# A change to a kernel

A Trainium2 kernel in raw Bass. Each change is traced through the code before it is run; then its result is given, and at the end why.

## The inputs

From the reference program:

~~~python
D_MODEL = 1024
BATCH = 1
SEQ = 512
DEPTH = 2
MIX_W = 768
XATT_HEADS = 4
XATT_DH = 64
XATT_W = XATT_HEADS * XATT_DH
MEM_LEN = 256
CONV_K = 3
ML_HEADS = 6
ML_DH = MIX_W // ML_HEADS
CHUNK = 128
D_IN_CONV = 3 * MIX_W + XATT_W
D_IN_MLSTM = 4 * MIX_W + 2 * ML_HEADS + XATT_W
N_CONV = (DEPTH + 1) // 2
N_MLSTM = DEPTH // 2
N_EXPERTS = 32
N_GROUPS = 8
EXPERTS_PER_GROUP = N_EXPERTS // N_GROUPS
TOP_K = 2
D_FF = 512
MOE_BLOCK = 128
ALPHA = (2.0 * DEPTH) ** 0.25
BETA = (8.0 * DEPTH) ** -0.25
LN_EPS = 1e-5
kernel_name = "hybrid_conv_mlstm_xattn_moe_deepnorm"
_drawn_inputs = setup_inputs
def setup_inputs(seed: int = 0) -> dict:
    key = jax.random.key(seed)
    ks = jax.random.split(key, 20)
    f32 = jnp.float32
    nrm = lambda k, s, sc: jax.random.normal(k, s, f32) * sc
    gate_i = nrm(ks[5], (N_MLSTM, ML_HEADS), 0.1)
    gate_f = jax.random.uniform(ks[6], (N_MLSTM, ML_HEADS), f32, 3.0, 6.0)
    return {
        "x": nrm(ks[0], (BATCH, SEQ, D_MODEL), 1.0),
        "mem": nrm(ks[1], (BATCH, MEM_LEN, D_MODEL), 1.0),
        "conv_w_in": nrm(ks[2], (N_CONV, D_MODEL, D_IN_CONV), D_MODEL ** -0.5),
        "conv_w": nrm(ks[3], (N_CONV, CONV_K, MIX_W), CONV_K ** -0.5),
        "mlstm_w_in": nrm(ks[4], (N_MLSTM, D_MODEL, D_IN_MLSTM), D_MODEL ** -0.5),
        "mlstm_gate_b": jnp.concatenate([gate_i, gate_f], axis=-1),
        "mlstm_norm_g": 1.0 + nrm(ks[7], (N_MLSTM, MIX_W), 0.02),
        "w_kv_mem": nrm(ks[8], (DEPTH, D_MODEL, 2 * XATT_W), D_MODEL ** -0.5),
        "w_out": nrm(ks[9], (DEPTH, MIX_W + XATT_W, D_MODEL), (MIX_W + XATT_W) ** -0.5 * BETA),
        "ln1_g": 1.0 + nrm(ks[10], (DEPTH, D_MODEL), 0.02),
        "ln1_b": nrm(ks[11], (DEPTH, D_MODEL), 0.02),
        "ln2_g": 1.0 + nrm(ks[12], (DEPTH, D_MODEL), 0.02),
        "ln2_b": nrm(ks[13], (DEPTH, D_MODEL), 0.02),
        "router_w": nrm(ks[14], (D_MODEL, N_EXPERTS), D_MODEL ** -0.5),
        "router_b": nrm(ks[15], (N_EXPERTS,), 0.01),
        "w_gate": nrm(ks[16], (DEPTH, N_EXPERTS, D_MODEL, D_FF), D_MODEL ** -0.5),
        "w_up": nrm(ks[17], (DEPTH, N_EXPERTS, D_MODEL, D_FF), D_MODEL ** -0.5),
        "w_down": nrm(ks[18], (DEPTH, N_EXPERTS, D_FF, D_MODEL), D_FF ** -0.5 * BETA),
    }
def setup_inputs(seed=0):
    import zlib
    import numpy as np
    out = dict(_drawn_inputs(seed))
    spreads = {}
    factors = {'mlstm_norm_g': 3.743}
    for name, (base, spread) in spreads.items():
        noise = np.random.default_rng([zlib.crc32(name.encode()), seed]).standard_normal(out[name].shape)
        drawn = base * np.exp(spread * noise) if base else spread * noise
        out[name] = __import__('jax').numpy.asarray(drawn.astype(out[name].dtype))
    for name, factor in factors.items():
        out[name] = (out[name] * factor).astype(out[name].dtype)
    return out
~~~

## The kernel

This version passes the check below. Parts that the changes do not touch are left out, as marked.

~~~python
import concourse.bass as bass
from concourse import mybir
from contextlib import ExitStack
import itertools
F32 = mybir.dt.float32
F32R = mybir.dt.float32r
BF16 = mybir.dt.bfloat16
I32 = mybir.dt.int32
U32 = mybir.dt.uint32
ALU = mybir.AluOpType
ACT = mybir.ActivationFunctionType
AX = mybir.AxisListType
P = 128
D_MODEL = 1024
SEQ = 512
DEPTH = 2
# ... lines 17 to 25 left out
N_EXPERTS = 32
N_GROUPS = 8
PER_GROUP = N_EXPERTS // N_GROUPS
D_FF = 512
ALPHA = (2.0 * DEPTH) ** 0.25
LN_EPS = 1e-5
TT = SEQ // P
KT = D_MODEL // P
MT = MEM_LEN // P
BLK = 64
RING = 3
W_UNIT = 4096
W_EXP = 3 * W_UNIT
UNITS = 3 * RING + 1
STREAM = [("gu", 0, 0), ("gu", 0, 1)]
for _e in range(1, N_EXPERTS):
    STREAM += [("gu", _e, 0), ("gu", _e, 1), ("dn", _e - 1, 0)]
STREAM += [("dn", N_EXPERTS - 1, 0)]
SLOTS = 128
BIG = 1e30
SMALLS = 352
# ... lines 47 to 53 stand in the diff
    def bind(self, eng):
        self.eng = eng
    def then(self, ins):
        ins.then_inc(self.sem, 1)
        self.n += 1
        self.eng.wait_ge(self.sem, self.n)
def build_trunk(nc, x, xT_in, memT_in, conv_slabs, conv_qm, mlstm_w_in, smalls, w_kv_mem, w_out,
                ln1_g, ln1_b, ln2_g, ln2_b, w_pack, out):
    ctx = ExitStack()
    with ctx:
        phase_sems = []
        def sb(name, shape, dt=F32, at=ctx):
            return at.enter_context(nc.sbuf_tensor(name, shape, dt))
        def sem(name, at=ctx):
# ... lines 68 to 78 left out
        x_sb = sb("x_sb", [P, TT, D_MODEL])
# ... lines 80 to 83 left out
        before = sb("before", [P, P], BF16)
        ones_bf = sb("ones_bf", [P, P], BF16)
# ... lines 86 to 88 left out
        zero_bf = sb("zero_bf", [P, 1], BF16)
# ... lines 90 to 95 left out
        stats, mv = sb("stats", [P, TT, 2, 6]), sb("mv", [P, TT, 4])
# ... lines 97 to 113 left out
        bank = [ctx.enter_context(nc.psum_tensor(f"bank{i}", [P, 512], F32)) for i in range(8)]
# ... lines 115 to 130 left out
        in_mem2 = sem("in_mem2")
        in_kv_half = [in_kv[1], sem("in_kv1_values")]
        in_unit = [None] * DEPTH
        def place_of(kind, e, h=0):
            n = STREAM.index((kind, e, h))
            return PLACE[n % UNITS], n // UNITS
        def unit(i):
            if i == 3 * RING:
                return xT[:, :, :].rearrange("p k s -> p (k s)")
            return ring[:, i * W_UNIT:(i + 1) * W_UNIT]
# ... lines 141 to 143 left out
            return unit(i).rearrange("p (f c d) -> p f c d", f=2, c=2)
        def load_unit(eng, l, n):
# ... lines 146 to 159 stand in the diff
        class Attention:
            def __init__(self, tag, at, qmT, kT, v, probs, probsT, vec):
                self.qmT, self.kT, self.v, self.probs, self.probsT = qmT, kT, v, probs, probsT
                self.top, self.total, self.inv = vec
                self.scored, self.maxed, self.exped, self.normed, self.turned, self.copied, self.valued, self.out = (
                    sem(f"att_{n}_{tag}", at) for n in ("scored", "maxed", "exped", "normed", "turned", "copied",
# ... lines 166 to 169 left out
            def pe(self, pe, step, p):
# ... lines 171 to 179 left out
                elif step == "T":
                    pe.wait_ge(self.normed, 2 * p + 2)
# ... lines 182 to 197 left out
            def dve(self, dve, step, p):
                if step == "S":
# ... lines 200 to 210 left out
                    for j in range(2):
                        dve.wait_ge(self.exped, 2 * p + j + 1)
                        dve_chain.then(nc.vector.reciprocal(self.inv[:, 4 * j:4 * j + 4], self.total[:, 4 * j:4 * j + 4]))
                        nc.vector.tensor_tensor(self.probs[:, 4 * j:4 * j + 4, :], self.probs[:, 4 * j:4 * j + 4, :],
                                                self.inv[:, 4 * j:4 * j + 4].unsqueeze(2).broadcast_to([P, TT, MEM_LEN]),
                                                ALU.mult).then_inc(self.normed, 1)
# ... lines 217 to 249 left out
        def conv_blocks(ph, pad, onehot, ln_rows):
# ... lines 251 to 284 left out
            pieces = [st for st in units if st[0] in ("cg", "xin", "bg", "qm")]
# ... lines 286 to 588 left out
        def out_blocks(l, ph, mem_l, pad, ln_rows, conv, xgT0, ln2_rows, xturned, xcopied, stored, indexed):
            s = lambda n: sem(f"p1_{n}_{l}", ph)
# ... lines 591 to 599 left out
            slot1, idx_f, most = own("slot1", TT, N_GROUPS), own("idx_f", N_GROUPS), own("most", 3)
            turned_x = [pad[:, 1024 * i:1024 * (i + 1)].rearrange("p (k s) -> p k s", k=KT) for i in range(2)]
            first_rows = pad[:, 2048:2560].rearrange("p (t j r) -> p t j r", t=TT, j=2)
# ... lines 603 to 605 left out
            in_ln, a_done, b_done, half_summed, summed = s("in_ln"), s("a"), s("b"), s("half_summed"), s("summed")
            turned, copied, routed, scaled_logit, scored = s("turned"), s("copied"), s("routed"), s("logit"), s("scored")
# ... lines 608 to 614 stand in the diff
            second_bank = lambda t: bank[3] if t == TT - 1 else bank[4 + t % 2]
            logits_of = lambda t: bank[t % 2][:, 0:N_EXPERTS]
            strips_of = lambda t: bank[t % 2][:, P:2 * P]
            pos_of = lambda t: bank[t % 2][:, POS_AT:POS_AT + PICKED]
            totals = CODE_BANK[:, POS_AT:POS_AT + PICKED]
            def out_sp(sp):
                if conv:
                    conv["taps_done"](sp)
                for row, dst in ((ln1_g, ln_g), (ln1_b, ln_b)):
                    sp.dma_start(dst[:, :], row[l].unsqueeze(0).broadcast_to([P, D_MODEL])).then_inc(in_ln, 16)
# ... lines 625 to 632 left out
                for t in range(TT - 1):
# ... lines 634 to 636 left out
                    sp.wait_ge(normed, t + 1)
                    sp.dma_start(x1_dram[l].rearrange("(t p h) d -> p t (h d)", t=TT, h=2)[:, t, :],
                                 x_sb[:, t, :]).then_inc(stored, 16)
                sp.wait_ge(b_done, TT)
# ... lines 641 to 646 stand in the diff
                    (w_hi, w_lo), (h_hi, h_lo) = ((a[:, k, :] for a in w_half[n]), (a[:, k, t * P:(t + 1) * P] for a in h_half))
                    for i, (a, b) in enumerate(((h_hi, w_hi), (h_lo, w_hi), (h_hi, w_lo))):
# ... lines 649 to 652 left out
                def rests(t):
                    if t == 2:
                        pe.wait_ge(summed, 1)
                    else:
                        pe.wait_ge(half_summed, t + 1)
# ... lines 658 to 662 left out
                def mains(t, ks, parts):
# ... lines 664 to 667 left out
                    if ks[-1] == KT - 1:
                        last.then_inc(b_done if w_half[1][0] in parts else rests_read, 1)
                def second(t, ks):
# ... lines 671 to 674 left out
                    if ks[-1] == KT - 1:
                        last.then_inc(b_done, 1)
                def turn(t, b):
                    if b == 0:
                        pe.wait_ge(half_summed, t + 1)
                    else:
                        pe.wait_ge(summed, t + 1)
# ... lines 682 to 689 left out
                def may_route(t, b):
                    pe.wait_ge(copied, 2 * t + b + 1)
                    if b == 0 and t < 2:
                        pe.wait_ge(half_summed, t + 1)
                    elif b == 0:
                        pe.wait_ge(first_marked, 2 * t - 2)
# ... lines 696 to 712 left out
                def count(t):
                    pe.wait_ge(chosen, t + 1)
                    for q in range(t + 1):
# ... lines 716 to 737 stand in the diff
                    for _ in range(6):
                        nc.tensor.matmul(bank[7][:, :], ones_bf[:, :], zero_bf[:, :].broadcast_to([P, 512]), start=True, stop=True)
# ... lines 740 to 778 left out
                route_strips(2)
                mains(3, range(3, 5), (w_hi,))
# ... lines 781 to 800 stand in the diff
                    for g in range(N_GROUPS):
                        at = (g * TT + t) * CODES
                        last = nc.tensor.matmul(CODE_BANK[:, at:at + CODES], onehot[:, t, g, :], slot_code[:, t, :],
                                                start=True, stop=True)
                for q in range(TT):
                    last = nc.tensor.matmul(totals, ones_bf[:, :], taken[:, q, :], start=(q == 0), stop=(q == TT - 1))
                last.then_inc(coded, 1)
            def out_act(act):
                def turned_in(t, b):
# ... lines 810 to 812 left out
                    nc.scalar.copy(turned_x[t % 2][:, 4 * b:4 * b + 4, :],
                                   T_BANK[b][:, :].rearrange("p (k s) -> p k s", k=4)).then_inc(copied, 1)
                def sqrt_next():
                    nc.scalar.activation(spare[:, :], eps_col[:, :], ACT.Sqrt)
                def strips_in(t):
                    act.wait_ge(routed, 2 * t + 1)
                    nc.scalar.copy(strips[:, :], strips_of(t)).then_inc(strips_out, 1)
# ... lines 820 to 825 left out
                for k in range(KT if conv else 6):
# ... lines 827 to 830 left out
                    nc.scalar.copy(h_half[0][:, k, :], headsT[:, k, :]).then_inc(hi_ready, 1)
                act.wait_ge(in_w_out[l], 16)
                for k in range(KT):
                    nc.scalar.copy(w_half[1][0][:, k, :], w_raw[1][:, k, :]).then_inc(hi_ready, 1)
                sqrt_next()
                turned_in(0, 0)
                for t in range(TT):
# ... lines 838 to 841 left out
                    if t < TT - 1:
                        strips_in(t)
# ... lines 844 to 858 stand in the diff
                def residual(o, t, n, done):
                    half = x_sb[:, t, n * 512:(n + 1) * 512]
                    V.scalar_tensor_tensor(half, half, ALPHA, o[:, :], ALU.mult, ALU.add).then_inc(done, 1)
                def finish_sum(t):
                    xt, m = x_sb[:, t, :], mv[:, t, :]
                    dve.wait_ge(b_done, t + 1)
                    residual(second_bank(t), t, 1, summed)
                    dve.wait_ge(summed, t + 1)
                    then(V.bn_stats(stats[:, t, 1, :], xt[:, 512:1024]))
                    V.bn_aggr(m[:, 0:2], stats[:, t, :, :]).then_inc(var_ready, 1)
# ... lines 869 to 874 left out
                def scale(t, z=slice(0, D_MODEL)):
                    V.scalar_tensor_tensor(x_sb[:, t, z], x_sb[:, t, z], mv[:, t, 2:3], ln_b[:, z], ALU.mult, ALU.add
                                           ).then_inc(normed, 1)
                def scale_logits(t):
# ... lines 879 to 882 left out
                    V.scalar_tensor_tensor(logit[:, :], logits_of(t), mv[:, t, 2:3],
                                           shares[:, 1, :], ALU.mult, ALU.add).then_inc(scaled_logit, 1)
# ... lines 885 to 903 left out
                def place(t):
# ... lines 905 to 908 left out
                    V.tensor_tensor(first_rows[:, t, :, :], pos1[:, t, 0:2].unsqueeze(2).broadcast_to([P, 2, BLK]),
                                    row1_of_block[:, :].unsqueeze(1).broadcast_to([P, 2, BLK]), ALU.is_equal).then_inc(first_marked, 1)
                    V.scalar_tensor_tensor(slot1[:, t, :], pos[:, N_EXPERTS:PICKED], 1.0, taken[:, t, N_EXPERTS:PICKED], ALU.add, ALU.mult
                                           ).then_inc(first_marked, 1)
# ... lines 913 to 926 left out
                V.tensor_reduce(part_shares[:, :, :], gw[:, :, :, :].rearrange("p m k e -> p m e k"), AX.X, ALU.add).then_inc(gw_ready, 1)
# ... lines 928 to 934 left out
                V.scalar_tensor_tensor(gw[:, 0, :, :], shares[:, 0, :].unsqueeze(1).broadcast_to([P, KT, N_EXPERTS]), -1.0 / D_MODEL,
                                       gw[:, 0, :, :], ALU.mult, ALU.add).then_inc(gw_ready, 1)
                for t in range(TT):
                    dve.wait_ge(half_summed, t + 1)
# ... lines 939 to 967 left out
                dve.wait_ge(first_marked, 2 * TT)
                for t in range(TT):
                    V.tensor_reduce(slot_code[:, t, 2:CODES], pos1[:, t, :].rearrange("p (g j) -> p j g", j=PER_GROUP), AX.X, ALU.max)
                    V.tensor_tensor(onehot[:, t, :, :], slot1[:, t, :].unsqueeze(2).broadcast_to([P, N_GROUPS, SLOTS]),
                                    row1_of_slot[:, :].unsqueeze(1).broadcast_to([P, N_GROUPS, SLOTS]),
                                    ALU.is_equal).then_inc(marked, 1)
                dve.wait_ge(coded, 1)
                codes = CODE_BANK[:, 0:N_GROUPS * TT * CODES].rearrange("p (g t c) -> p g t c", t=TT, c=CODES)
                then(V.tensor_reduce(idx_f[:, :], codes[:, :, :, 0:2], AX.XY, ALU.add))
                V.tensor_scalar(tok_of_slot[:, :], idx_f[:, :], -1.0, float(SEQ), ALU.mult, ALU.add).then_inc(indexed, 1)
                then(V.tensor_reduce(slot_pos[:, :, :], codes[:, :, :, 2:CODES].rearrange("p g t c -> p g c t"), AX.X, ALU.add))
                V.tensor_reduce(most[:, 0:1], totals[:, 0:N_EXPERTS], AX.X, ALU.max)
# ... lines 980 to 986 stand in the diff
            w = R0[:, 0:KT * slabs[0][1]].rearrange("p (k n) -> p k n", k=KT)
# ... lines 988 to 996 left out
        def expert_phase(l, mem_l):
            ph = ExitStack()
            ph.callback(end_phase)
            last_layer = l == DEPTH - 1
            with ph:
                s = lambda n: sem(f"{n}_{l}", ph)
# ... lines 1003 to 1020 left out
                picked, xturned, xcopied, gu_done, activated, hid_done = (
                    s("p2_" + n) for n in ("picked", "xturned", "xcopied", "gu_done", "activated", "hid_done"))
                hturned, hcopied, y_done, y_copied = (s("p2_" + n) for n in ("hturned", "hcopied", "y_done", "y_copied"))
                gates_split, gates_coded, gates_read, gated_ready, gturned, gcopied = (
                    s("p2_" + n) for n in ("gates_split", "gates_coded", "gates_read", "gated", "gturned", "gcopied"))
# ... lines 1026 to 1032 stand in the diff
                turned, copied, w1_hi = s("p3_turned"), s("p3_copied"), s("p3_w1_hi")
                kv_done, kv_copied = s("p3_kv_done"), s("p3_kv_copied")
                x2_split = s("p3_x2_split")
                X_BANK, H_BANK, GU_BANK, Y_BANK, ACC = bank[0], bank[1], bank[2:4], bank[4:6], bank[6:8]
                onehot, parts = mem_l["onehot"], mem_l["gate_parts"]
                x1_rows = x1_dram[l].rearrange("(s h) d -> s (h d)", h=2)
                to_rows = out[0] if last_layer else x2_dram
                LAST = N_EXPERTS - 1
                wkv = R2[:, 4096:8192].rearrange("p (h k n) -> p h k n", h=2, k=KT)
                memT = spent.rearrange("p (k m) -> p k m", k=KT)
                by_tile = lambda a, t, b: a[:, 4 * b:4 * b + 4, t * P:(t + 1) * P]
                turn_bank = lambda t, b: bank[(0, 6, 2, 4)[t] + b]
# ... lines 1045 to 1051 stand in the diff
                    def _(sp):
                        def unit_free(n):
                            kind, e, h = STREAM[n]
                            if kind == "gu":
                                sp.wait_ge(gu_done, 2 * e + h + 1)
                            else:
                                sp.wait_ge(y_done, e + 1)
                        def vacated(place):
                            unit_free(max(n for n in range(len(STREAM)) if PLACE[n % UNITS] == place))
                        if l == 0:
                            conv_sp(sp)
# ... lines 1063 to 1074 stand in the diff
                            at, _ = place_of("dn", e)
                            unit_free(len(STREAM) - 2 + i - UNITS)
                            for f, done in ((0, in_unit[l][at]), (1, last_dn[i])):
                                sp.dma_start(down_view(at)[:, f], w_pack[l, e, 2].rearrange("p (f c d) -> p f c d", f=2, c=2)[:, f]
                                             ).then_inc(done, 16)
                        if not last_layer:
# ... lines 1081 to 1084 left out
                            sp.dma_start(memT, memT_in.rearrange("p (k m) -> p k m", k=KT)).then_inc(in_mem2, 16)
# ... lines 1086 to 1090 left out
                        for i in range(3):
                            sp.wait_ge(scattered[i], 16 * len(range(i, N_GROUPS, 3)))
                        if not last_layer:
                            for t in range(TT):
                                sp.dma_start(x_sb[:, t, :], x2_dram[t * P:(t + 1) * P, :]).then_inc(back[t], 16)
# ... lines 1096 to 1098 left out
                    def _(pool):
# ... lines 1100 to 1110 left out
                        pool.wait_ge(xturned, 2)
                        for g in range(3):
                            gather(g)
                        pool.wait_ge(in_ln, 32)
                        for rows in (ln_g, ln_b):
# ... lines 1116 to 1121 stand in the diff
                                                         ).then_inc(scattered[g % 3], 16)
                            if g + 3 < N_GROUPS:
# ... lines 1124 to 1126 left out
                    def _(pe):
                        def turn_rows(k):
# ... lines 1129 to 1133 left out
                            pe.wait_ge(xcopied, k)
# ... lines 1135 to 1139 left out
                            last.then_inc(xturned, 1)
                        def gate_up(e, halves=(0, 1)):
                            if e >= 2:
                                pe.wait_ge(hid_done, e - 1)
                            for h in halves:
                                pe.wait_ge(xcopied, 2 * (e // 2) + h + 1)
                                unit_landed(pe, l, "gu", e, h)
                                gu = gate_up_view(place_of("gu", e, h)[0])
                                for c in range(4):
                                    for f in range(2):
# ... lines 1150 to 1161 stand in the diff
                            if e:
                                pe.wait_ge(hcopied, e)
# ... lines 1164 to 1177 left out
                        def down(e, halves=(0, 1)):
                            if halves == (1,):
                                pe.wait_ge(last_dn[e - LAST + 1], 16)
                            else:
                                unit_landed(pe, l, "dn", e)
                                pe.wait_ge(hcopied, e + 1)
                                if e >= 2:
                                    pe.wait_ge(y_copied, e - 1)
                            dn = down_view(place_of("dn", e)[0])
                            for f in halves:
                                for c in range(2):
                                    for n in range(2):
                                        last = nc.tensor.matmul(Y_BANK[e % 2][64 * n:64 * n + 64, :], hidT[e % 2][:, c, 64 * f:64 * f + 64],
                                                                dn[:, f, c, 512 * n:512 * n + 512],
                                                                start=(f == 0 and c == 0), stop=(f == 1 and c == 1))
                            if 1 in halves:
                                last.then_inc(y_done, 1)
                        def combine(e):
                            g, j = e // PER_GROUP, e % PER_GROUP
                            pe.wait_ge(y_copied, e + 1)
                            pe.wait_ge(gcopied, e // 2 + 1)
                            if e == 0:
# ... lines 1200 to 1209 stand in the diff
                            for g in groups:
                                for t in range(TT):
                                    at = (g * TT + t) * 3 * PER_GROUP
                                    last = nc.tensor.matmul(ACC[0][:, at:at + 3 * PER_GROUP], onehot[:, t, g, :],
                                                            parts[:, t, :, :].rearrange("p q j -> p (q j)"), start=True, stop=True)
                            if N_GROUPS - 1 in groups:
                                last.then_inc(gates_coded, 1)
# ... lines 1217 to 1254 left out
                        if not last_layer:
                            def turn_back(t):
                                pe.wait_ge(back[t], 16)
                                if t == 0:
                                    pe.wait_ge(acc_read, N_GROUPS)
# ... lines 1260 to 1267 left out
                            pe.wait_ge(in_mem2, 16)
# ... lines 1269 to 1282 left out
                            for _ in range(40):
                                nc.tensor.matmul(turn_bank(0, 0)[:, 0:P], ones_bf[:, :], ones_bf[:, :], start=True, stop=True)
                    @block.scalar
                    def _(act):
# ... lines 1287 to 1290 left out
                            nc.scalar.activation(hid[e % 2][:, :], GU_BANK[e % 2][:, 0:256], ACT.Silu).then_inc(activated, 1)
                        def put_out(e):
# ... lines 1293 to 1299 stand in the diff
                                                 bias=eps_col[:, :]).then_inc(std_ready, 1)
# ... lines 1301 to 1303 left out
                        out_act(act)
# ... lines 1305 to 1313 left out
                        if not last_layer:
                            for i in range(4):
                                act.wait_ge(kv_done, i + 1)
                                nc.scalar.copy((kmT if i < 2 else vm)[:, i % 2, :], bank[2 + i][:, 0:256]).then_inc(kv_copied, 1)
# ... lines 1318 to 1323 left out
                            for t in range(TT):
                                for b in range(2):
                                    act.wait_ge(turned, 2 * t + b + 1)
                                    nc.scalar.copy(by_tile(x2_half[0], t, b), in_bank(t, b)).then_inc(copied, 1)
                    @block.vector
                    def _(dve):
# ... lines 1330 to 1332 left out
                        def mark_rows(g):
                            if g == 0:
                                dve.wait_ge(stored, 16 * TT)
                                dve.wait_ge(xturned, 2)
                            if g >= 2:
                                dve.wait_ge(xturned, 4 * (g - 1))
# ... lines 1339 to 1349 left out
                        def copy_gates(q):
                            dve.wait_ge(gturned, q + 1)
                            dve.wait_ge(hturned, 2 * q + 2)
                            if q >= 2:
                                dve.wait_ge(combined, 2 * q - 2)
                            V.tensor_copy(gateT[q % 2], H_BANK[:, 2 * P:4 * P].rearrange("p (j r) -> p j r", j=2)).then_inc(gcopied, 1)
                        def rows_in(k):
                            q, h = k // 2, k % 2
                            dve.wait_ge(xturned, k + 1)
# ... lines 1359 to 1361 left out
                            V.tensor_copy(xgT[q % 2][:, 4 * h:4 * h + 4, :], o[:, :].rearrange("p (c r) -> p c r", c=4)).then_inc(xcopied, 1)
# ... lines 1363 to 1365 left out
                        def hidden_in(e):
                            dve.wait_ge(hturned, e + 1)
                            if e >= 2:
                                dve.wait_ge(y_done, e - 1)
# ... lines 1370 to 1382 stand in the diff
                            if g == 0:
                                dve.wait_ge(ln_spread, 2)
# ... lines 1385 to 1387 left out
                            V.scalar_tensor_tensor(x, x, m[:, 2:3], ln_b, ALU.mult, ALU.add).then_inc(normed, 1)
# ... lines 1389 to 1396 left out
                        dve.wait_ge(gates_coded, 1)
                        V.tensor_reduce(slot_gate[:, :, :], ACC[0][:, 0:N_GROUPS * TT * 3 * PER_GROUP].rearrange(
                            "p (g t j) -> p g j t", t=3 * TT, j=PER_GROUP), AX.X, ALU.add).then_inc(gates_read, 1)
                        dve.wait_ge(gates_read, 1)
# ... lines 1401 to 1407 left out
                        for e in range(2, N_EXPERTS):
# ... lines 1409 to 1416 left out
                            if j == 0 and g + 1 < N_GROUPS:
                                mark_rows(g + 1)
# ... lines 1419 to 1424 stand in the diff
                            for j in range(3):
                                V.memset(by_k(w1_half[0][0])[:, :, 32 * j + ML_HEADS:32 * j + 32].bitcast(F32), 0.0)
                            for i in range(W1_EARLY):
                                dve.wait_ge(w1_hi, i + 1)
                                for g, (part, of) in enumerate(first_slab_weights(i)):
# ... lines 1430 to 1438 left out
        def later_blocks(l, ph, x1_rows, to_rows, ln_g, ln_b, scattered, acc_read):
            s = lambda n: sem(f"later_{n}_{l}", ph)
# ... lines 1441 to 1452 left out
            gated_ready, xturned, xcopied, gu_done, activated, hid_done = (
                s(n) for n in ("gated", "xturned", "xcopied", "gu_done", "activated", "hid_done"))
            hturned, hcopied, y_done, y_copied, gturned, gcopied = (
                s(n) for n in ("hturned", "hcopied", "y_done", "y_copied", "gturned", "gcopied"))
            combined, added, in_gu1, in_dn1, gated_half, code_summed = (
                s(n) for n in ("combined", "added", "in_gu", "in_dn", "gated_half", "code_summed"))
            again, scaled, var_ready, std_ready, normed, put = (
# ... lines 1460 to 1479 left out
            def later_sp(sp):
                def before():
                    for i in range(3):
                        sp.wait_ge(scattered[i], 16 * len(range(i, N_GROUPS, 3)))
                    for t in range(TT):
                        sp.dma_start(x_sb[:, t, :], x1_rows[t * P:(t + 1) * P, :]).then_inc(again, 16)
                def step(e, n, b):
                    sp.wait_ge(y_done, n + 1)
                    for h, done in ((0, in_gu1), (1, in_gu1), (2, in_dn1)):
                        sp.dma_start(unit(3 + h), w_pack[l, bass.ds(e, 1), h].rearrange("o p x -> p (o x)")).then_inc(done, 16)
                def after():
                    for t in range(TT):
                        sp.wait_ge(normed, t + 1)
                        sp.dma_start(to_rows[t * P:(t + 1) * P, :], x_sb[:, t, :]).then_inc(put, 16)
                    sp.wait_ge(put, 16 * TT)
                turns(sp, step, before=before, after=after)
            def later_pool(pool):
                def step(e, n, b):
                    pool.wait_ge(xturned, n + 1)
                    pool.wait_ge(code_read, n + 1)
                    nc.gpsimd.tensor_tensor(rows_idx, idx, no_rows, ALU.add).then_inc(indexed, 1)
# ... lines 1501 to 1628 left out
        def mlstm_phase():
# ... lines 1630 to 1632 left out
            with ph:
# ... lines 1634 to 1681 left out
                pieces = [st for st in script if st[0] not in ("S", "T", "V", "cols")]
# ... lines 1683 to 1732 left out
                with nc.Block() as block:
                    @block.gpsimd
                    def _(pool):
# ... lines 1736 to 1743 left out
                    def _(sp):
# ... lines 1745 to 1759 left out
                    def _(pe):
# ... lines 1761 to 1822 left out
                    def _(act):
                        act_chain.bind(act)
                        then = act_chain.then
                        def take_out(m):
                            what, n, b, _ = results[m]
# ... lines 1828 to 1884 left out
                    def _(dve):
# ... lines 1886 to 1961 left out
        def cell_phase(ph, locals_of):
# ... lines 1963 to 1983 left out
            with nc.Block() as block:
                @block.sync
                def _(sp):
# ... lines 1987 to 1990 left out
                def _(pool):
# ... lines 1992 to 1995 left out
                def _(pe):
# ... lines 1997 to 2097 left out
                def _(act):
# ... lines 2099 to 2131 left out
                def _(dve):
# ... lines 2133 to 2288 left out
        at = 320 + DEPTH * KT * i
# ... lines 2290 to 2309 left out
~~~

## The check

Each version is built for the chip and then run in the instruction-level simulator with its race detector on. The run must end, and the outputs must be finite and agree with the reference within bounds. A version can fail by a data race, a semaphore race, a deadlock, NaN or inf, wrong values, a read of memory that it has not written, or a refusal by the build. The simulator fills memory that was never written with NaN and refuses most reads of bytes that still belong to an earlier tile.

## Change 1, to the kernel above

~~~diff
--- before.py
+++ after.py
@@ -47,7 +47,8 @@
 GATE_ROWS = 96 + ML_HEADS
 PLACE = (0, 1, 2, 5, 4, 6, 8, 7, 3, 9)
 EARLY = (0, 0)
-HALVED = 2
+FIRST_PIECES = (tuple((a, a + 1024) for a in range(0, 4096, 1024)), ((0, 1024), (1024, 2048), (2048, 4096)),
+                ((0, 2048), (2048, 4096)))
 class Chain:
     def __init__(self, sem):
         self.sem, self.n = sem, 0
@@ -146,14 +147,14 @@
             kind, e, h = STREAM[n]
             at = PLACE[n % UNITS]
             eng.dma_start(unit(at), w_pack[l, e, 2 if kind == "dn" else h]).then_inc(in_unit[l][at], 16)
-        def load_half(eng, l, n, a):
+        def load_piece(eng, l, n, a):
             kind, e, h = STREAM[n]
-            at, z = PLACE[n % UNITS], slice(W_UNIT // 2 * a, W_UNIT // 2 * (a + 1))
+            at, z = PLACE[n % UNITS], slice(*FIRST_PIECES[n - UNITS][a])
             eng.dma_start(unit(at)[:, z], w_pack[l, e, 2 if kind == "dn" else h][:, z]).then_inc(in_unit[l][at], 16)
         def unit_landed(eng, l, kind, e, h=0):
             i, use = place_of(kind, e, h)
-            by_halves = use and i in PLACE[:HALVED]
-            eng.wait_ge(in_unit[l][i], 16 * (use + (2 if by_halves else 1)))
+            pieces = len(FIRST_PIECES[PLACE.index(i)]) if use and i in PLACE[:len(FIRST_PIECES)] else 1
+            eng.wait_ge(in_unit[l][i], 16 * (use + pieces))
         def halves_at(name, shape, hi_at, lo_at):
             return [nc.alloc_sbuf_tensor_at(f"{name}_{part}", shape, F32R, offset=at)
                     for part, at in (("hi", hi_at), ("lo", lo_at))]
@@ -608,7 +609,7 @@
             var_ready, std_ready, inv_ready, normed = s("var"), s("std"), s("inv"), s("normed")
             strips_out = s("strips_out")
             chosen, counted, first_marked, marked, coded = s("chosen"), s("counted"), s("first"), s("marked"), s("coded")
-            CODE_BANK, FIRST_BANK, T_BANK, GW_BANK = bank[1], bank[2:4], bank[6:8], bank[6]
+            CODE_BANK, FIRST_BANK, T_BANK, GW_BANK = bank[1], (bank[5], bank[4]), bank[6:8], bank[6]
             CODES, PICKED, POS_AT = 2 + PER_GROUP, N_EXPERTS + N_GROUPS, 256
             w_raw, w_half = w_out_raw, w_out_half
             h_half = heads_half[l]
@@ -641,6 +642,18 @@
                 for n in (8, 9):
                     load_unit(sp, l, n)
                 sp.wait_ge(normed, TT + 1)
+            def pick_first(pe, t, h):
+                pe.wait_ge(first_marked, 2 * t + 1)
+                pe.wait_ge(normed, t + 2 if t == TT - 1 and h else t + 1)
+                if t == 0:
+                    pe.wait_ge(summed, 2 + h)
+                for c in range(4):
+                    at = 512 * h + c * P
+                    last = nc.tensor.matmul(FIRST_BANK[h][:, c * P:(c + 1) * P], x_sb[:, t, at:at + P],
+                                            first_rows[:, t, :, :].rearrange("p j r -> p (j r)"),
+                                            start=(t == 0 and c == 0), stop=(t == TT - 1 and c == 3))
+                if t == TT - 1:
+                    last.then_inc(xturned, 1)
             def out_pe(pe):
                 first_ks = range(KT if conv else 6)
                 def project(o, n, t, k, first=False):
@@ -716,22 +729,6 @@
                         last = nc.tensor.matmul(pos_of(t), before[:, :] if q == t else ones_bf[:, :],
                                                 taken[:, q, :], start=(q == 0), stop=(q == t))
                     last.then_inc(counted, 1)
-                def clear_first(h):
-                    if h:
-                        pe.wait_ge(summed, TT)
-                    else:
-                        pe.wait_ge(half_summed, 3)
-                    nc.tensor.matmul(FIRST_BANK[h][:, :], ones_bf[:, :], zero_bf[:, :].broadcast_to([P, 512]), start=True, stop=False)
-                def pick_first(t, h):
-                    pe.wait_ge(first_marked, 2 * t + 1)
-                    pe.wait_ge(normed, t + 2 if t == TT - 1 and h else t + 1)
-                    for c in range(4):
-                        at = 512 * h + c * P
-                        last = nc.tensor.matmul(FIRST_BANK[h][:, c * P:(c + 1) * P], x_sb[:, t, at:at + P],
-                                                first_rows[:, t, :, :].rearrange("p j r -> p (j r)"),
-                                                start=False, stop=(t == TT - 1 and c == 3))
-                    if t == TT - 1:
-                        last.then_inc(xturned, 1)
                 if conv:
                     conv["all_read"](pe)
                 else:
@@ -781,20 +778,17 @@
                 route_sum(2)
                 route(3, 0)
                 mains(3, range(5, KT), (w_hi,))
-                clear_first(0)
-                pick_first(0, 0)
+                pick_first(pe, 0, 0)
                 turn(TT - 1, 1)
-                pick_first(1, 0)
+                pick_first(pe, 1, 0)
                 route(TT - 1, 1)
                 count(TT - 2)
-                clear_first(1)
-                pick_first(0, 1)
-                pick_first(1, 1)
-                pick_first(2, 0)
+                pick_first(pe, 0, 1)
+                pick_first(pe, 1, 1)
+                pick_first(pe, 2, 0)
                 count(TT - 1)
-                pick_first(2, 1)
-                for h in range(2):
-                    pick_first(TT - 1, h)
+                pick_first(pe, 2, 1)
+                pick_first(pe, TT - 1, 0)
             def code_rows(pe):
                 for t in range(TT):
                     pe.wait_ge(marked, t + 1)
@@ -844,15 +838,18 @@
                     squash(t)
                     if t < TT - 1:
                         sqrt_next()
-                for h in range(2):
-                    act.wait_ge(xturned, h + 1)
-                    if h == 0:
-                        act.wait_ge(b_done, TT)
-                    nc.scalar.copy(xgT0[:, 4 * h:4 * h + 4, :],
-                                   FIRST_BANK[h][:, :].rearrange("p (c r) -> p c r", c=4)).then_inc(xcopied, 1)
+                act.wait_ge(xturned, 1)
+                act.wait_ge(b_done, TT)
+                for j in range(2):
+                    z = slice(BLK * j, BLK * (j + 1))
+                    last = nc.scalar.copy(xgT0[:, 0:4, z], FIRST_BANK[0][:, :].rearrange("p (c r) -> p c r", c=4)[:, :, z])
+                    if j == 0:
+                        last.then_inc(xcopied, 1)
                 act.wait_ge(normed, TT + 1)
                 act.dma_start(x1_dram[l].rearrange("(t p h) d -> p t (h d)", t=TT, h=2)[:, TT - 1, :],
                               x_sb[:, TT - 1, :]).then_inc(stored, 16)
+                act.wait_ge(xturned, 2)
+                nc.scalar.copy(xgT0[:, 4:8, :], FIRST_BANK[1][:, :].rearrange("p (c r) -> p c r", c=4)).then_inc(xcopied, 1)
             def out_dve(dve):
                 then = dve_chain.then
                 V = nc.vector
@@ -980,7 +977,7 @@
                 then(V.tensor_reduce(most[:, 1:2], totals[:, N_EXPERTS:PICKED], AX.X, ALU.max))
                 then(V.scalar_tensor_tensor(most[:, 2:3], most[:, 1:2], float(BLK - SLOTS), most[:, 0:1], ALU.add, ALU.max))
                 then(V.tensor_copy(most_rows[0:1, 0:1], most[0:1, 2:3]))
-            return out_sp, out_pe, code_rows, out_act, out_dve
+            return out_sp, out_pe, pick_first, code_rows, out_act, out_dve
         slabs = [(4 * MIX_W, 2 * ML_HEADS + XATT_W)] + [(512 * i, 512) for i in range(6)]
         by_k = lambda a: a[:, :].rearrange("p (k n) -> p k n", k=KT)
         def first_slab_weights(i):
@@ -1026,7 +1023,7 @@
                 combined, acc_read, var_ready, std_ready, normed, in_ln = (
                     s("p2_" + n) for n in ("combined", "acc_read", "var", "std", "normed", "in_ln"))
                 last_dn = [s(f"p2_last_dn{i}") for i in range(2)]
-                half_read = s("p2_half_read")
+                part_read = s("p2_part_read")
                 in_unit[l] = [s(f"in_unit_{i}") for i in range(UNITS)]
                 back = [s(f"p3_back{t}") for t in range(TT)]
                 ln_spread = s("p2_ln_spread")
@@ -1045,7 +1042,7 @@
                 in_bank = lambda t, b: turn_bank(t, b)[:, :].rearrange("p (k s) -> p k s", k=4)
                 later_sp, later_pool, later_pe, later_act, later_dve = later_blocks(
                     l, ph, x1_rows, to_rows, ln_g, ln_b, scattered, acc_read)
-                out_sp, out_pe, code_rows, out_act, out_dve = out_blocks(
+                out_sp, out_pe, pick_first, code_rows, out_act, out_dve = out_blocks(
                     l, ph, mem_l, pad, ln_rows, conv, xgT[0], (ln_g, ln_b), xturned, xcopied, stored, indexed)
                 with nc.Block() as block:
                     @block.sync
@@ -1063,12 +1060,15 @@
                         out_sp(sp)
                         for row, dst in ((ln2_g, ln_g), (ln2_b, ln_b)):
                             sp.dma_start(dst[0:1, :], row[l].unsqueeze(0)).then_inc(in_ln, 16)
-                        for n in range(UNITS, UNITS + HALVED):
-                            sp.wait_ge(half_read, n - UNITS + 1)
-                            load_half(sp, l, n, 0)
-                            unit_free(n - UNITS)
-                            load_half(sp, l, n, 1)
-                        for n in range(UNITS + HALVED, len(STREAM) - 2):
+                        read = 0
+                        for i, pieces in enumerate(FIRST_PIECES):
+                            for a in range(len(pieces) - 1):
+                                read += 1
+                                sp.wait_ge(part_read, read)
+                                load_piece(sp, l, UNITS + i, a)
+                            unit_free(i)
+                            load_piece(sp, l, UNITS + i, len(pieces) - 1)
+                        for n in range(UNITS + len(FIRST_PIECES), len(STREAM) - 2):
                             unit_free(n - UNITS)
                             load_unit(sp, l, n)
                         for i, e in enumerate((LAST - 1, LAST)):
@@ -1116,6 +1116,9 @@
                             nc.gpsimd.partition_broadcast(rows[:, :], rows[0:1, :]).then_inc(ln_spread, 1)
                         for g in range(N_GROUPS):
                             pool.wait_ge(normed, g + 1)
+                            if g == N_GROUPS - 3:
+                                for done in last_dn if last_layer else (in_mem2,):
+                                    pool.wait_ge(done, 16)
                             nc.gpsimd.indirect_dma_start(to_rows,
                                                          bass.IndirectOffsetOnAxis(ap=tok_of_slot[:, g:g + 1], axis=0),
                                                          xg[g % 3], None, bounds_check=SEQ - 1, oob_is_err=False
@@ -1150,12 +1153,14 @@
                                         last = nc.tensor.matmul(GU_BANK[e % 2][64 * f:64 * f + 64, :],
                                                                 xgT[e // 2 % 2][:, 4 * h + c, 64 * (e % 2):64 * (e % 2) + 64],
                                                                 gu[:, c, f, :], start=(h == 0 and c == 0), stop=(h == 1 and c == 3))
-                                    if c == 1 and 2 * e + h < HALVED:
-                                        last.then_inc(half_read, 1)
+                                    if 2 * e + h < len(FIRST_PIECES) and 1024 * c + 1024 in [end for _, end in FIRST_PIECES[2 * e + h][:-1]]:
+                                        last.then_inc(part_read, 1)
+                                    if e == 0 and h == 0 and c == 2:
+                                        pick_first(pe, TT - 1, 1)
                                     if e == 1 and h == 1 and c % 2:
                                         code_gates(range(2 * c - 2, 2 * c + 2))
                                 last.then_inc(gu_done, 1)
-                                if e == 0 and h == 0:
+                                if e == 0 and h == 1:
                                     code_rows(pe)
                         def turn_hidden(e):
                             pe.wait_ge(hid_done, e + 1)
@@ -1200,10 +1205,14 @@
                                 pe.wait_ge(gates_read, 1)
                             elif j == 0:
                                 pe.wait_ge(acc_read, g)
+                            elif e == LAST:
+                                pe.wait_ge(gates_read, 2)
                             for n in range(2):
                                 rows = slice(64 * n, 64 * n + 64)
                                 last = nc.tensor.matmul(ACC[n][:, :], gateT[e // 2 % 2][rows, e % 2, :], y[e % 2][rows, :],
                                                         start=(j == 0), stop=(j == PER_GROUP - 1))
+                                if e == LAST and n == 0:
+                                    last.then_inc(gates_coded, 1)
                             last.then_inc(combined, 1)
                         def code_gates(groups):
                             pe.wait_ge(gates_split, 1)
@@ -1293,7 +1302,8 @@
                             act.wait_ge(y_done, e + 1)
                             if e >= 2:
                                 act.wait_ge(combined, e - 1)
-                            nc.scalar.copy(y[e % 2][:, :], Y_BANK[e % 2][:, :]).then_inc(y_copied, 1)
+                            z = slice(0, 256 if e == LAST else 512)
+                            nc.scalar.copy(y[e % 2][:, z], Y_BANK[e % 2][:, z]).then_inc(y_copied, 1)
                         def std(g):
                             act.wait_ge(var_ready, g + 1)
                             nc.scalar.activation(mv[:, g % TT, 3:4], mv[:, g % TT, 1:2], ACT.Sqrt,
@@ -1370,13 +1380,21 @@
                             V.tensor_copy(hidT[e % 2][:, :, :].rearrange("p c r -> p (c r)"), H_BANK[:, 0:256]).then_inc(hcopied, 1)
                         def finish(g):
                             x, m = xg[g % 3], mv[:, g % TT, :]
-                            dve.wait_ge(combined, PER_GROUP * (g + 1))
-                            for n in range(2):
+                            def add(n):
                                 half = x[:, 512 * n:512 * n + 512]
-                                last = V.scalar_tensor_tensor(half, half, ALPHA, ACC[n][:, :], ALU.mult, ALU.add)
-                            last.then_inc(acc_read, 1)
+                                return V.scalar_tensor_tensor(half, half, ALPHA, ACC[n][:, :], ALU.mult, ALU.add)
+                            if g == N_GROUPS - 1:
+                                dve.wait_ge(gates_coded, 2)
+                                then(add(0))
+                                V.bn_stats(stats[:, g % TT, 0, :], x[:, 0:512])
+                                dve.wait_ge(combined, PER_GROUP * (g + 1))
+                            else:
+                                dve.wait_ge(combined, PER_GROUP * (g + 1))
+                                add(0)
+                            add(1).then_inc(acc_read, 1)
                             dve.wait_ge(acc_read, g + 1)
-                            V.bn_stats(stats[:, g % TT, 0, :], x[:, 0:512])
+                            if g < N_GROUPS - 1:
+                                V.bn_stats(stats[:, g % TT, 0, :], x[:, 0:512])
                             then(V.bn_stats(stats[:, g % TT, 1, :], x[:, 512:1024]))
                             V.bn_aggr(m[:, 0:2], stats[:, g % TT, :, :]).then_inc(var_ready, 1)
                             dve.wait_ge(var_ready, g + 1)
@@ -1419,6 +1437,9 @@
                             hidden_in(e)
                             if e % 2:
                                 copy_gates(e // 2)
+                        dve.wait_ge(y_done, N_EXPERTS)
+                        dve.wait_ge(combined, LAST - 1)
+                        V.tensor_copy(y[LAST % 2][:, 256:512], Y_BANK[LAST % 2][:, 256:512]).then_inc(gates_read, 1)
                         finish(N_GROUPS - 1)
                         later_dve(dve)
                         if not last_layer:
~~~

### Trace

1. The hunks in the diff's order.
 - `HALVED` becomes `FIRST_PIECES`, with 4, 3 and 2 column pieces.
 - `load_half` becomes `load_piece`, and `unit_landed` counts pieces on `in_unit`.
 - `FIRST_BANK` moves from banks 2, 3 to banks 5, 4.
 - `pick_first` leaves `out_pe`; `clear_first` goes, replaced by a `start` flag and a wait on `summed`.
 - The last `pick_first(…, 1)` moves into `gate_up(0)`.
 - ACT copies `xgT0` half 0 in two pieces, stores the last rows, then copies half 1.
 - SP loads by pieces on `part_read`; Pool gains a wait at g = 5.
 - `code_rows` moves from h = 0 to h = 1.
 - `combine(LAST)` waits `gates_read` 2 and raises `gates_coded`.
 - `put_out(LAST)` copies columns 0:256; DVE copies 256:512; `finish(7)` adds the halves separately.

2. Piece counts. PE increments `part_read` where `1024 * c + 1024` is a non-final end. That is c = 0, 1, 2 for (0,0), c = 0, 1 for (0,1) and c = 1 for (1,0), six in all. SP waits 1, 2, 3, then `unit_free(0)`; 4, 5, then `unit_free(1)`; 6, then `unit_free(2)`, which is `gu_done >= 3`. The counts agree.

3. Landing counts. Place 0 receives 16 for use 0, then four pieces for use 1, total 80; the wait is 16 * (1 + 4) = 80. Use 2 adds 16, giving 96 = 16 * (2 + 4). Place 1 gives 64 at use 1, and place 2 gives 48. `STREAM` has 96 entries, so the loop from 13 to 93 plus the two split loads covers it. Each wait asks for the full sum, which is what the Trainium skill's DMA page requires for data to have landed.

4. Are banks 5 and 4 free for `pick_first`? `second_bank` gives bank 4 for t = 0, bank 5 for t = 1, bank 4 for t = 2 and bank 3 for t = 3. Half 0 waits `summed` 2, after DVE read bank 5 for t = 1. Half 1 waits `summed` 3, after bank 4 for t = 2. `if t == 0: pe.wait_ge(summed, 2 + h)` closes it.

5. Does dropping the zero matmul break the sums? With t = 0, c = 0 the start flag clears the bank's written bits. c = 1..3 write other columns without it, find clear bits and overwrite; t = 1..3 then accumulate. No other printed write enters bank 5 or 4 before the group ends: inside `gate_up(0)` the neighbouring group is in bank 2. The PSUM page allows one `first_mm` for disjoint columns, so the values stand.

6. Banks 2 and 3 for `gate_up`. The removed waits were `half_summed` 3 and `summed` TT. PE still passes `half_summed` 4 in `turn(3, 0)` and `summed` 4 in `turn(3, 1)`, before either `GU_BANK`. The order is kept.

7. The split `xgT0` copy. `xcopied` 1 follows j = 0, columns 0:64, exactly what expert 0 reads at h = 0. Expert 1 reads 64:128, and PE has by then passed `xcopied` 2 at (0, h = 1). ACT is strict FIFO, so the j = 1 copy precedes the half 1 copy that carries the increment. Bank 4 is rewritten by `down(0)` only after `hcopied` 1, which follows `gate_up(0)` and so `xcopied` 2.

8. Could the moved `pick_first(3, 1)` deadlock? PE waits `first_marked` 7 and `normed` 5 inside `gate_up(0)`. `first_marked` needs the counts, issued earlier by `count(TT - 1)`; `normed` 5 comes from DVE's split scale. DVE reaches `coded` later, from `code_rows` after h = 1. That h = 1 needs `xcopied` 2, which ACT gives after `normed` 5 and `xturned` 2. No printed link returns to `coded`. The call list for `gate_up` is left out.

9. Pool at g = 5. In the last layer it waits both `last_dn` sums of 16, whose loads wait for `STREAM[84]` and `STREAM[85]` to be read. Groups 6 and 7 were gathered at g = 3 and g = 4, and g = 5 starts no gather, so PE does not need this scatter. For layer 0, `in_mem2` is loaded before SP's printed wait on `scattered`. The lines just before that load are left out; no printed cycle appears.

10. `finish(7)`. `gates_coded` is 1 from `code_gates` and 2 from `combine(LAST)` at n = 0. DVE then reads bank 6 while PE writes bank 7; different banks. `then(add(0))` precedes the first `bn_stats`, and `combined` 32 precedes `add(1)`. `acc_read` still reaches 8.

11. The split `put_out(LAST)`. Is y complete before PE reads it? PE waits `y_copied` 32 for columns 0:256 and, since 31 % 4 = 3, takes the `elif e == LAST` branch to wait `gates_read` 2 for the rest. Overwriting y[1] waits `combined` 30 on both engines, after `combine(29)`. The SBUF side is ordered.

12. The PSUM side of the same copy. `Y_BANK[31 % 2]` is `bank[5]`. ACT issues `nc.scalar.copy(y[e % 2][:, z], Y_BANK[e % 2][:, z])` after `y_done` 32 and `combined` 30. DVE issues `V.tensor_copy(y[LAST % 2][:, 256:512], Y_BANK[LAST % 2][:, 256:512])` after the same two values. Both cover all 128 partitions of one 2 KiB bank. Does any wait put one after the other? DVE does not wait on `y_copied`, and ACT does not wait on `gates_read`. Both are released by the same last matmul of `down(31)`, with 256 columns each, so the reads overlap.

13. Do disjoint columns or two reads excuse it? The PSUM page says a collision is judged by bank and quadrant rather than address, and names ScalarE read against VectorE read at disjoint columns as raising `PSUM_COLLISION` with wrong data. Elsewhere the kernel keeps engines apart on a bank: `copy_gates` waits `hturned` although it reads other columns than the hidden turn writes. Whether the simulator reports two reads is not shown.

14. Weighing. Counts, bank moves, accumulation and the new waits close. What remains is bank 5 read by ACT and DVE together, once per layer, released by the same event. The forecast is a PSUM bank conflict there, first met at the tail of layer 0's expert phase; the doubt is whether read against read is checked.

Verdict before the run: it fails with a data race (chance of passing: 44 in 100).

### Result

The version failed with a data race.

~~~text
PsumBankConflict: PSUM bank conflict (core 0): DVE READ(bank5) and the earlier Activation READ(bank5) both use PSUM bank 5, partitions 0-31, and nothing orders them: the earlier instruction is Activation instruction #190 and engine DVE is only synchronized with Activation instructions through #188.
Prior Instruction I-4052 : ACT TensorCopy wait:S[p2_combined_0]>=30 out=[dt.float32@pad_0_set+512:[[2560, 128], [1, 256]]] in=[dt.float32@bank5_set:[[512, 128], [1, 256]]]  update:S[p2_y_copied_0]++1
Current Instruction I-5120 : DVE TensorCopy wait:S[p2_combined_0]>=30 out=[dt.float32@pad_0_set+768:[[2560, 128], [1, 256]]] in=[dt.float32@bank5_set+256:[[512, 128], [1, 256]]]  update:S[p2_gates_read_0]++1
~~~

## Trying a fix

Step 12 found it. ACT #190, I-4052, reads `bank5` columns 0:256 and raises `p2_y_copied_0`. DVE I-5120 reads columns 256:512 but knows ACT only through #188. DVE must wait for `y_copied` 32; this keeps both partial copies and the column split.

~~~diff
--- before.py
+++ after.py
@@ -1439,4 +1439,5 @@
                                 copy_gates(e // 2)
                         dve.wait_ge(y_done, N_EXPERTS)
+                        dve.wait_ge(y_copied, N_EXPERTS)
                         dve.wait_ge(combined, LAST - 1)
                         V.tensor_copy(y[LAST % 2][:, 256:512], Y_BANK[LAST % 2][:, 256:512]).then_inc(gates_read, 1)
~~~

`put_out` raises `y_copied` once per expert, so 32 means that ACT's last read of bank 5 is complete. That copy waits for `y_done` 32 and `combined` 30, neither of which needs DVE's new copy, so no cycle appears. PE still waits for both halves. The remaining risk is a fault after this point: the separate sums in `finish(7)`, Pool's wait at g = 5, or the last layer. Their printed orders close, which favours a pass. Chance of passing: 85 in 100.

The patched version passed the check.

The run confirms that one wait on `y_copied` ends the conflict and lets both layers finish; on a chip the patched version was not run. It cures the fault by ordering the two reads; they can no longer overlap, although the copy stays split between ACT and DVE. "DVE must wait" is too strong: ACT could wait for DVE, or rows 0:64 and 64:128, in different quadrants, could be split instead. Neither was run, and whether ACT could wait without a deadlock also rests on the order of its calls to `put_out` and `std`, which is left out. The kept waits on `y_done` and `combined` are now implied by the new one.

## Why change 1 failed

The deciding rule is on the Trainium skill's PSUM page: two engines are kept apart by bank and quadrant, reads against reads included, so disjoint columns excuse nothing. Before the change ACT alone evacuated `Y_BANK`, so no second reader had to be ordered; `y_done` and `y_copied` kept its reads apart from PE's writes.

A chip could return wrong data here: the page reports this kind of pair, when the streams overlap, as raising `PSUM_COLLISION` and mostly returning wrong data. This kernel on a chip: not run.

The trace in hindsight. The forecast was right. Step 12 decided it, and its finding that no wait stands between the copies holds. Step 13 supplied the rule and left open whether the simulator reports two reads; the message settles that it does.

Step 12's "so the reads overlap" goes beyond the message, which shows only that nothing orders them. Its "released by the same last matmul of `down(31)`" is also unproven: both copies wait for `combined` 30 too, and the lines that place `combine(29)` before or after `down(31)` are left out.

Step 6 relies on `turn(3, 0)`, whose call is left out. Step 9 relies on the body under `if g + 3 < N_GROUPS:`, also left out; steps 8 and 9 each name another gap. The patched version keeps the piece counts, the bank moves, the moved `pick_first`, the Pool wait, the split `finish(7)` and both partial copies, so the simulator accepts them together; none was tested alone.

To carry over. When a PSUM evacuation is split between ScalarE and VectorE, check that a semaphore orders the two or that they use different banks or quadrants; disjoint columns and read-only access do not make it safe.
